# A change to a kernel

A Trainium2 kernel in Tile. Each change is traced through the code before it is run; then its result is given, and at the end why.

## The inputs

From the reference program:

~~~python
D_MODEL = 2048
BATCH = 1
SEQ = 256
DEPTH = 1
D_FF = 5632
EPS = 1e-6
SSM_WIDTH = 1024
SSM_GROUP = 16
SSM_GROUPS = SSM_WIDTH // SSM_GROUP
SSM_STATE = 64
DT_MIN = 1e-3
DT_MAX = 1e-1
N_HEADS = 16
N_KV = 4
HEADS_PER_KV = N_HEADS // N_KV
HEAD_DIM = 64
CMP_LEN = 32
CMP_STRIDE = 16
CMP_HID = 256
SEL_BLOCK = 64
N_SEL = 16
WINDOW = 512
Q_BLOCK = 128
SEL_FORCE = 1e4
NEG_INF = -1e30
N_BUCKETS = 32
MAX_DIST = 1024
Q_COLS = N_HEADS * HEAD_DIM
KV_COLS = N_KV * HEAD_DIM
NSA_GATE_COLS = 3 * N_HEADS
IN_COLS = SSM_WIDTH + Q_COLS + 6 * KV_COLS + NSA_GATE_COLS + 2 * D_MODEL
kernel_name = "hybrid_s5_nsa_macaron_block"
~~~

The reference program's inputs, by name, type and shape:

~~~text
x: float32 [1, 256, 2048]
ffn1_pre_g: float32 [1, 2048]
ffn1_w_gate: float32 [1, 2048, 5632]
ffn1_w_up: float32 [1, 2048, 5632]
ffn1_w_down: float32 [1, 5632, 2048]
ffn1_post_g: float32 [1, 2048]
mix_pre_g: float32 [1, 2048]
w_in: float32 [1, 2048, 7728]
ssm_a_re: float32 [1, 64, 64]
ssm_a_im: float32 [1, 64, 64]
ssm_log_dt: float32 [1, 64]
ssm_b_re: float32 [1, 64, 64, 16]
ssm_b_im: float32 [1, 64, 64, 16]
ssm_c_re: float32 [1, 64, 16, 64]
ssm_c_im: float32 [1, 64, 16, 64]
ssm_d: float32 [1, 1024]
ssm_glu_w1: float32 [1, 1024, 2048]
ssm_glu_w2: float32 [1, 1024, 2048]
cmp_pos: float32 [1, 32, 64]
cmp_k_w1: float32 [1, 2048, 256]
cmp_k_w2: float32 [1, 256, 64]
cmp_v_w1: float32 [1, 2048, 256]
cmp_v_w2: float32 [1, 256, 64]
nsa_w_o: float32 [1, 1024, 2048]
w_out: float32 [1, 2048, 2048]
mix_post_g: float32 [1, 2048]
ffn2_pre_g: float32 [1, 2048]
ffn2_w_gate: float32 [1, 2048, 5632]
ffn2_w_up: float32 [1, 2048, 5632]
ffn2_w_down: float32 [1, 5632, 2048]
ffn2_post_g: float32 [1, 2048]
rel_bias: float32 [32, 16]
~~~

## The kernel

This version passes the check below. Parts that the changes do not touch are left out, as marked.

~~~python
import math
from contextlib import ExitStack, nullcontext
import numpy as np
import concourse.bass as bass
import concourse.tile as tile
from concourse import bacc, mybir
from concourse.bass_utils import run_bass_kernel_spmd
F32 = mybir.dt.float32
F32R = mybir.dt.float32r
I32 = mybir.dt.int32
AF = mybir.ActivationFunctionType
ALU = mybir.AluOpType
AX = mybir.AxisListType
PSUM = bass.MemoryType.PSUM
DRAM = bass.MemoryType.DRAM
D = 2048
DFF = 5632
NT = 2
KD = D // 128
NBD = D // 512
KF = DFF // 128
NBF = DFF // 512
NQ = 8
EPS = 1e-6
NEG = -1e30
FAST_BLOCKS = {"ffn1": range(5, 10), "ffn2": range(1, 10)}
FAST_PAIRS = (1, 3, 5)
DOWN_FAST = (8, 9, 10, 11, 12, 13)
DOWN_MAIN = [0, 1, 2, 3, 8, 4, 9, 5, 6, 10, 7, 11, 14, 15, 12, 16, 13, 17]
DOWN_ORDER = (DOWN_MAIN + [18, 19, 20, 21], DOWN_MAIN)
DOWN_KEPT = (18, 19, 20, 21)
RAW_BUFS = 5
SPLIT_BUFS = 4
AHEAD = 3
WORK_BUFS = 13
ACC_BUFS = 4
LAG = 3
GATE_ORDER = (1, 2, 3, 0)
EARLY_GATES = 3
OPENING = [(0, 0), 1, 2, (0, 1), (1, 0), 3, (0, 2), (1, 1), 4, (0, 3), (1, 2), (1, 3)]
ORDER = {5: 1, 6: 2, 7: 3}
MAGIC = 12582912.0
# ... lines 43 to 47 left out
GELU_C = math.sqrt(2.0 / math.pi)
BUCKET_STARTS = list(range(16)) + [16, 21, 27, 35, 46, 59, 77, 99, 128, 166, 216, 256]
class Stream:
    def __init__(self, tc, pool, items):
        self.nc = tc.nc
        self.tc = tc
        self.rest = None
        self.pool = pool
        self.items = items
        self.loads = [i for i, x in enumerate(items) if x[0] is not None]
        self.sums_pool = None
        self.raw = {}
        self.parts = {}
        self.alloc = {}
        self.rounded = []
        self.pos = 0
        self.loaded = 0
        self.freed = 0
        self.split = 0
    def load(self, n):
        while self.loaded < min(self.freed + RAW_BUFS, len(self.loads)) and self.loads[self.loaded] < n:
            i = self.loads[self.loaded]
            ap, k, c = self.items[i][:3]
            t = self.pool.tile([128, 1024], F32, name="raw", tag="raw", bufs=RAW_BUFS)
            self.nc.sync.dma_start(t[:, : k * c], ap)
            self.raw[i] = t[:, : k * c].rearrange("p (k c) -> p k c", k=k)
            self.loaded += 1
    def _parts(self, r, hl):
        nc = self.nc
        k, c = r.shape[1:]
        h, l = (x[:, : k * c].rearrange("p (k c) -> p k c", k=k) for x in hl)
        with self.behind(self.rounded[-1] if self.rounded else None):
            self.rounded.append(nc.scalar.activation(h, r, AF.Copy).ins)
        with self.behind(self.rest):
            self.rest = nc.vector.tensor_tensor(l, r, h.bitcast(F32), op=ALU.subtract).ins
        return h, l
    def behind(self, ins):
        return nullcontext() if ins is None else self.tc.issue_after(ins)
    def _pair(self):
        return [self.pool.tile([128, 1024], F32R, name=n, tag=n, bufs=SPLIT_BUFS) for n in ("hi", "lo")]
    def _split(self):
        V = self.nc.vector
        i = self.split
        _, k, c, group, kind = self.items[i]
        if kind is None:
            if group is None:
                hl = self._pair()
            elif group in self.alloc:
                t = self.alloc[group]()
                hl = [t[:, :1024], t[:, 1024:]]
            else:
                return False
            self.parts[i] = self._parts(self.raw.pop(i), hl)
            self.freed += 1
        elif kind == 0:
            if self.sums_pool is None:
                return False
            x, y = self.raw[i], self.raw[i + 1]
            self.sums = self.sums_pool.tile([128, 4, 512], F32, name="sums", tag="sums", bufs=1)
            V.tensor_tensor(self.sums[:, 0:2], x, y[:, 1:2].to_broadcast([128, 2, 512]), op=ALU.add)
            self.parts[i] = self._parts(x, self._pair())
        elif kind == 1:
            x, y = self.raw.pop(i - 1), self.raw.pop(i)
            t = self.sums
            V.tensor_tensor(t[:, 2], t[:, 0], x[:, 1], op=ALU.add)
            V.tensor_tensor(t[:, 3], t[:, 2], y[:, 0], op=ALU.add)
            hl = [self.sums_pool.tile([128, 512], F32R, name=n, tag=n, bufs=2) for n in ("hi1", "lo1")]
            self.parts[i] = self._parts(y[:, 0:1], hl)
            self.freed += 2
        else:
            self.parts[i] = self._parts(self.sums[:, 2 * kind - 4:2 * kind - 2], self._pair())
        self.split += 1
        return True
    def next(self):
        i = self.pos
        self.pos += 1
        while self.split < min(i + AHEAD + 1, len(self.items)):
            self.load(i + RAW_BUFS + AHEAD + 1)
            if not self._split():
                break
        self.load(i + RAW_BUFS + AHEAD + 1)
        return self.parts.pop(i)
class Spaces:
    def __init__(self, single, sums):
        self.single, self.sums = single, sums
        self.n = 0
    def tile(self, shape, dtype, name, tag, bufs):
        if name == "sums":
            return self.sums
        self.n += 1
        return self.single[:, (self.n - 1) % 2]
def body(tc, a):
    nc = tc.nc
    V, S, G, T = nc.vector, nc.scalar, nc.gpsimd, nc.tensor
    es = ExitStack()
    cp = es.enter_context(tc.tile_pool(name="const", bufs=1))
    st = es.enter_context(tc.tile_pool(name="stage", bufs=4))
    ap_ = es.enter_context(tc.tile_pool(name="act", bufs=1))
    wk = es.enter_context(tc.tile_pool(name="work", bufs=WORK_BUFS))
    dp = es.enter_context(tc.tile_pool(name="scratch", bufs=1, space=DRAM))
    ps = es.enter_context(tc.tile_pool(name="acc", bufs=ACC_BUFS, space=PSUM))
    xp = es.enter_context(tc.tile_pool(name="xp", bufs=8 - ACC_BUFS, space=PSUM))
    def work(dt=F32):
        return wk.tile([128, 512], dt, name="wk", tag="wk")
    ident = cp.tile([128, 128], F32, name="ident")
    G.memset(ident, 1.0)
    G.affine_select(out=ident, in_=ident, compare_op=ALU.is_equal, fill=0.0, base=0,
                    pattern=[[-1, 128]], channel_multiplier=1)
    mhalf = cp.tile([128, 1], F32, name="mhalf")
    V.memset(mhalf, -0.5)
    S.activation(cp.tile([128, 1], F32, name="ready"), mhalf, AF.Copy)
    items = []
    def queue(ap, first=None, last=None, held=0):
        n = ap.shape[0]
        for i in range(n):
            group = first if first and SPLIT_BUFS <= i < 8 else last if i >= n - held else None
            items.append((ap[i], 2, ap.shape[2] // 2, group, None))
    def queue_fast(ap, first, blocks):
        n = 0
        for nb in range(NBF):
            for q in range(16):
                fast = nb in blocks and q // 2 in FAST_PAIRS
                group = first if SPLIT_BUFS <= n < 8 else None
                items.append((ap[n], 2, 512, group, q % 2 if fast else None))
                n += 1
                if fast and q % 2:
                    items.extend((None, 2, 512, None, kind) for kind in (2, 3))
    def queue_out(ap, order, kept, fast, last):
        n = 0
        for half in range(2):
            for q in order[half]:
                for c in range(2):
                    items.append((ap[n], 2, 512, None, c if q in fast else None))
                    n += 1
                if q in fast:
                    items.extend((None, 2, 512, None, kind) for kind in (2, 3))
        for _ in range(2 * len(kept)):
            items.append((ap[n], 2, 512, last, None))
            n += 1
# ... lines 187 to 193 left out
    queue(a["w_o"])
    queue(a["w_out"], last="l2", held=8)
    queue_fast(a["ffn2_gu"], "f3", FAST_BLOCKS["ffn2"])
    queue_out(a["ffn2_d"], DOWN_ORDER, DOWN_KEPT, DOWN_FAST, "l3")
    stream = Stream(tc, st, items)
    xs = {}
    def load_x(t, c):
        xs[t, c] = work()
        nc.sync.dma_start(xs[t, c], a["x"][t * 128:(t + 1) * 128, c * 512:(c + 1) * 512])
    gains = cp.tile([128, 3, KD], F32, name="gains")
    nc.scalar.dma_start(gains, a["gains"])
# ... lines 205 to 210 left out
    def pump(n=1):
        for _ in range(n):
            if background:
                background.pop(0)()
    def block(lhs, nk, width=512, tick=None, held=0, between=None, behind=None, lag=0):
        acc = [ps.tile([128, 512], F32, name="acc", tag="acc") for _ in range(NT)]
        def products(parts, kk, t):
            wh, wl = parts
            for k in range(wh.shape[1]):
                lh, ll = lhs(t, kk + k)
                o = acc[t][:, :width]
                T.matmul(o, lh, wh[:, k, :], start=kk + k == 0, stop=False)
                T.matmul(o, lh, wl[:, k, :], start=False, stop=False)
                last_product[0] = T.matmul(o, ll, wh[:, k, :], start=False, stop=kk + k == nk - 1).ins
        kk = 0
        kept = []
        late = []
        while kk < nk:
            parts = stream.next()
            products(parts, kk, 0)
            if kk < nk - held:
                late.append((parts, kk))
                if len(late) > lag:
                    products(*late.pop(0), 1)
            else:
                kept.append((parts, kk))
                if late:
                    products(*late.pop(0), 1)
            kk += parts[0].shape[1]
            if tick is not None:
                tick(kk)
        for x in late:
            products(*x, 1)
        if held:
            if between is not None:
                between(acc)
            for n, (parts, k0) in enumerate(kept):
                ins = behind(n) if behind is not None else None
                with tc.issue_after(ins) if ins is not None else nullcontext():
                    products(parts, k0, 1)
        return acc
    def keep(name):
        pool = tc.tile_pool(name=name, bufs=1, reuse_waits="tile")
        pl = pool.__enter__()
        stream.alloc[name] = lambda: pl.tile([128, 2048], F32R, name="kept", tag="kept", bufs=8)
        return pool
    spare = [xp]
    def transpose4(src, cols=128, n=4):
        pool = spare[0]
        p = pool.tile([128, n, 128], F32, name="xp", tag=pool.name)
        for k in range(n):
            last_transpose[0] = T.transpose(p[:, k, :], src[:, k * cols:(k + 1) * cols], ident).ins
        return p
    last_transpose = [None]
    last_product = [None]
    act_h = [None] * NT
    act_l = [None] * NT
    def new_act(t):
        act_h[t] = ap_.tile([128, KD, 128], F32R, name=f"ah{t}", tag=f"ah{t}")
        act_l[t] = ap_.tile([128, KD, 128], F32R, name=f"al{t}", tag=f"al{t}")
    def act(t, kk):
        return act_h[t][:, kk, :], act_l[t][:, kk, :]
    def to_act(nat, t, c, gain):
        p = transpose4(nat)
        if gain is None:
            s = slice(4 * c, 4 * c + 4)
            S.activation(act_h[t][:, s, :], p, AF.Copy, scale=0.25)
            V.scalar_tensor_tensor(act_l[t][:, s, :], p, 0.25, act_h[t][:, s, :].bitcast(F32),
                                   op0=ALU.mult, op1=ALU.subtract)
            return
        for k in range(4):
            kk = 4 * c + k
            g = gains[:, gain, kk:kk + 1]
            S.activation(act_h[t][:, kk, :], p[:, k, :], AF.Copy, scale=g)
            V.scalar_tensor_tensor(act_l[t][:, kk, :], p[:, k, :], g, act_h[t][:, kk, :].bitcast(F32),
                                   op0=ALU.mult, op1=ALU.subtract)
    def square_sum(src, dst):
        j = work()
        S.activation(j, src, AF.Square, accum_out=dst)
    def rms_factor(sums, nm):
        s1 = cp.tile([128, 1], F32, name=nm + "s", tag=nm + "s")
        r = cp.tile([128, 1], F32, name=nm, tag=nm)
        V.tensor_reduce(s1, sums, axis=AX.X, op=ALU.add)
        V.tensor_scalar(s1, s1, 1.0 / D, EPS, op0=ALU.mult, op1=ALU.add)
        G.tensor_tensor(r, s1, mhalf, op=ALU.pow)
        return r
    def stats(nm):
        return [cp.tile([128, 4], F32, name=f"{nm}{t}", tag=f"{nm}{t}") for t in range(NT)]
    class Post:
        def __init__(self, gain_ap, half, resid, dst, nxt, nm):
            self.g, self.half, self.resid, self.dst, self.nxt, self.nm = gain_ap, half, resid, dst, nxt, nm
            self.ss = stats("po" + nm)
            self.tmp = [[None] * 4 for _ in range(NT)]
            self.res = [[None] * 4 for _ in range(NT)]
            self.r = [None] * NT
            self.part = [None] * NT
            self.rn = [None] * NT
            self.moved = [[] for _ in range(NT)]
            self.gb = {}
            self.ssn = stats("pr" + nm) if nxt is not None else None
        def gain(self, nb, pool=None):
            self.gb[nb] = pool.tile([128, 512], F32, name="gb", tag="gb", bufs=2) if pool else work()
            nc.sync.dma_start(self.gb[nb], self.g[0:1, nb * 512:(nb + 1) * 512].partition_broadcast(128))
        def take(self, x, nb, t, pool=None):
            j = pool.tile([128, 512], F32, name="junk", tag="junk", bufs=1) if pool else work()
            S.activation(j, x, AF.Square, accum_out=self.ss[t][:, nb:nb + 1])
            self.tmp[t][nb] = x if pool else work()
            f = 4.0 if self.half else 1.0
            behind = nullcontext()
            if nb == NBD - 2:
                self.part[t] = cp.tile([128, 1], F32, name=f"rs{self.nm}{t}", tag=f"rs{self.nm}{t}")
                V.tensor_reduce(self.part[t], self.ss[t][:, :nb + 1], axis=AX.X, op=ALU.add)
                V.tensor_scalar(self.part[t], self.part[t], f / D, f * EPS, op0=ALU.mult, op1=ALU.add)
            if nb == NBD - 1:
                self.r[t] = cp.tile([128, 1], F32, name=f"rp{self.nm}{t}", tag=f"rp{self.nm}{t}")
                behind = tc.issue_after(V.scalar_tensor_tensor(
                    self.r[t], self.ss[t][:, nb:nb + 1], f / D, self.part[t], op0=ALU.mult, op1=ALU.add).ins)
                G.tensor_tensor(self.r[t], self.r[t], mhalf, op=ALU.pow)
            with behind:
                V.tensor_tensor(self.tmp[t][nb], x, self.gb[nb], op=ALU.mult)
        def load_resid(self, t):
            for c in range(4):
                self.res[t][c] = work()
                nc.sync.dma_start(self.res[t][c], self.resid[t * 128:(t + 1) * 128, c * 512:(c + 1) * 512])
        def steps(self, t):
            if self.nxt is not None:
                new_act(t)
            for c in range(4):
                res = self.res[t][c]
                rs = slice(t * 128, (t + 1) * 128)
                cs = slice(c * 512, (c + 1) * 512)
                h = self.tmp[t][c]
                V.scalar_tensor_tensor(h, h, self.r[t], res, op0=ALU.mult, op1=ALU.add)
                nc.sync.dma_start(self.dst[rs, cs], h)
                if self.nxt is not None:
                    to_act(h, t, c, self.nxt)
                    self.moved[t].append(last_transpose[0])
                yield
            if self.nxt is not None:
                for c in range(4):
                    square_sum(self.tmp[t][c], self.ssn[t][:, c:c + 1])
                self.rn[t] = rms_factor(self.ssn[t], f"rn{self.nm}{t}")
    def run(gen):
        for _ in gen:
            pass
    def project_plain(lhs, nk, post, held, tick=None):
        for nb in range(NBD):
            post.gain(nb)
            if nb < NBD - 1:
                acc = block(lhs, nk, tick=tick)
                post.take(acc[0], nb, 0)
                post.take(acc[1], nb, 1)
            else:
                post.load_resid(0)
                def between(acc):
                    post.take(acc[0], nb, 0)
                    run(post.steps(0))
                    post.load_resid(1)
                def behind(n):
                    c = ORDER.get(n)
                    return post.moved[0][c] if c is not None and post.moved[0] else None
                acc = block(lhs, nk, tick=tick, held=held, between=between, behind=behind)
                post.take(acc[1], nb, 1)
        return post.steps(1)
    def first_block(name, gen):
        pool = keep(name)
        def tick(kk):
            next(gen, None)
        acc = block(act, KD, held=KD, tick=tick, between=lambda acc: run(gen))
        pool.__exit__(None, None, None)
        return acc
    def fast_left(sources, place):
        for i0, n, part in sources:
            def whole(t, j):
                w = work()[:, :n * 128].rearrange("p (n c) -> p n c", n=n)
                x, y = part(t, j)
                V.tensor_tensor(w, x.bitcast(F32), y.bitcast(F32), op=ALU.add)
                return w
# ... lines 389 to 392 left out
            V.tensor_tensor(a12, a12, a11, op=ALU.add)
            for j, x in enumerate((a22, a11, a21, a12)):
                h, l = place(j, i0, n)
                S.activation(h, x, AF.Copy)
                V.tensor_tensor(l, x, h.bitcast(F32), op=ALU.subtract)
    def fast_left_act(pool):
        step = 2 * (FAST_PAIRS[1] - FAST_PAIRS[0])
        def part(t, j):
            ks = slice(2 * FAST_PAIRS[0] + j, 2 * FAST_PAIRS[-1] + j + 1, step)
            return act_h[t][:, ks], act_l[t][:, ks]
        n = len(FAST_PAIRS)
        h, l = (pool.tile([128, 4, n, 128], F32R, name=nm) for nm in ("sh", "sl"))
        fast_left([(0, n, part)], lambda j, i, n: (h[:, j, i:i + n], l[:, j, i:i + n]))
        return lambda j, i: (h[:, j, i], l[:, j, i])
    class Both:
        def __init__(self, own, other, lhs, left, fast):
            self.other, self.lhs, self.left, self.fast = other, lhs, left, fast
            self.o = [[self.bank(own) for _ in range(2)] for _ in range(NT)]
            self.f = None
            self.started = set()
        def bank(self, pool):
            return pool.tile([128, 512], F32, name="bank", tag=pool.name)
        def product(self, key, out, lhs, w, j, last):
            (lh, ll), (wh, wl) = lhs, w
            T.matmul(out, lh, wh[:, j, :], start=key not in self.started, stop=False)
            T.matmul(out, lh, wl[:, j, :], start=False, stop=False)
            last_product[0] = T.matmul(out, ll, wh[:, j, :], start=False, stop=last).ins
            self.started.add(key)
        def half(self, parts, q, t, c, last):
            for j in range(2):
                self.product((t, c), self.o[t][c], self.lhs(t, 2 * q + j), parts, j, last and j == 1)
        def pairs(self, order, after, open_end=False):
            n_fast = sum(q in self.fast for q in order)
            for n, q in enumerate(order):
                if q in self.fast:
                    n_fast -= 1
                    self.fast_pair(q, n_fast == 0)
                else:
                    for c in range(2):
                        parts = stream.next()
                        for t in range(NT):
                            self.half(parts, q, t, c, q == order[-1] and not open_end)
                if n + 1 in after:
                    after[n + 1]()
        def fast_pair(self, q, end):
            if self.f is None:
                self.f = {i: self.bank(self.other) for i in (1, 5, 6, 7)}
            f, o, lhs, product = self.f, self.o, self.lhs, self.product
            i = self.fast.index(q)
            s1, s2, s3, s4 = (self.left(j, i) for j in range(4))
            w = stream.next()
            product(1, f[1], lhs(0, 2 * q), w, 0, end)
            product((0, 1), o[0][1], s4, w, 1, False)
            w = stream.next()
            product((0, 0), o[0][0], lhs(0, 2 * q + 1), w, 0, False)
            w = stream.next()
            product(5, f[5], s1, w, 0, end)
            product(7, f[7], s3, w, 1, end)
            w = stream.next()
            product(6, f[6], s2, w, 0, end)
            product((1, 0), o[1][0], lhs(1, 2 * q + 1), w, 1, False)
            if end:
                q1, w6, c12, c22 = (work() for _ in range(4))
                S.activation(q1, f[1], AF.Copy)
                V.tensor_tensor(w6, f[6], q1, op=ALU.add)
                V.tensor_tensor(c12, f[5], w6, op=ALU.subtract)
                V.tensor_tensor(w6, f[7], w6, op=ALU.add)
                V.tensor_tensor(c22, f[5], w6, op=ALU.subtract)
                self.sums = (q1, c12), (w6, c22)
        def total(self, t, c):
            x = self.sums[t][c]
            V.tensor_tensor(x, self.o[t][c], x, op=ALU.add)
            return x
    def both(left, own, other, after):
        b = Both(own, other, act, left, FAST_PAIRS)
        b.pairs(range(8), {FAST_PAIRS[-1] + 2: after})
        c = [[b.total(t, j) for j in range(2)] for t in range(NT)]
        return (c[0][0], c[1][0]), (c[0][1], c[1][1])
    def project(lhs, order, kept, fast, left, post, banks, pool, after):
        for half in range(2):
            nbs = (2 * half, 2 * half + 1)
            for nb in nbs:
                post.gain(nb, pool)
            b = Both(*banks, lhs, left, fast)
            spare[0] = banks[1]
            b.pairs(order[half], after[half], open_end=half == 1)
            if half == 0:
                for t in range(NT):
                    for c, nb in enumerate(nbs):
                        post.take(b.total(t, c), nb, t, pool)
                banks = banks[::-1]
        post.load_resid(0)
        held = []
        for c, nb in enumerate(nbs):
            for q in kept:
                parts = stream.next()
                held.append((parts, q, c))
                b.half(parts, q, 0, c, q == kept[-1])
            post.take(b.total(0, c), nb, 0, pool)
        run(post.steps(0))
        post.load_resid(1)
        for n, (parts, q, c) in enumerate(held):
            m = ORDER.get(n)
            ins = post.moved[0][m] if m is not None and post.moved[0] else None
            with tc.issue_after(ins) if ins is not None else nullcontext():
                b.half(parts, q, 1, c, q == kept[-1])
            if q == kept[-1]:
                post.take(b.total(1, c), nbs[c], 1, pool)
        spare[0] = xp
        return post.steps(1)
    def ffn(name, rr, gen, post, last, tables=False):
        g0 = first_block(name, gen) if gen is not None else opening(name)
        pools = []
        def open_pool(nm):
            pools.append(tc.tile_pool(name=nm, bufs=1, reuse_waits="tile"))
            return pools[-1].__enter__()
        hp = first_pool = open_pool("hTa")
        pre = [None]
        if tables:
            pre[0] = tc.tile_pool(name="pre", bufs=1, reuse_waits="tile")
            with tc.issue_after(stream.rounded[9]):
                s5_tables(pre[0].__enter__())
        hT = []
        pend = []
        def tick(kk):
            if kk == 8 and pend:
                pend.pop()()
            pump(1 + (kk % 8 == 0))
        def finish(nb, hs):
            def f():
                nonlocal hp
                if nb == 8:
                    hp = open_pool("hTb")
                x = hp.tile([128, NT, 2, 4, 128], F32R, name="hT", tag="hT", bufs=3 if nb >= 8 else 8)
                hT.append(x)
                for t in range(NT):
                    p = transpose4(hs[t])
                    S.activation(x[:, t, 0], p, AF.Copy)
                    V.tensor_tensor(x[:, t, 1], p, x[:, t, 0].bitcast(F32), op=ALU.subtract)
            return f
        fast = FAST_BLOCKS["ffn1" if tables else "ffn2"]
        left = fp = None
        for nb in range(NBF):
            if nb in fast:
                def after(nb=nb):
                    if nb == fast[-1]:
                        fp.__exit__(None, None, None)
                        stream.sums_pool = None
                    if pend:
                        pend.pop()()
# ... lines 543 to 546 left out
            else:
                g = g0 if nb == 0 else block(act, KD, tick=tick)
                def tick_u(kk, nb=nb):
                    nonlocal left, fp
                    pump(1 + (kk % 8 == 0))
                    if nb + 1 == fast[0] and kk == (16 if tables else 4):
                        if tables:
                            pump(len(background))
                            pre[0].__exit__(None, None, None)
                        fp = tc.tile_pool(name="fast", bufs=1, reuse_waits="tile")
                        stream.sums_pool = fp.__enter__()
                        left = fast_left_act(stream.sums_pool)
                u = block(act, KD, tick=tick_u)
            hs = []
            for t in range(NT):
                sg = work()
                h = work()
                S.activation(sg, g[t], AF.Silu, scale=rr(t))
                V.scalar_tensor_tensor(h, u[t], rr(t), sg, op0=ALU.mult, op1=ALU.mult)
                hs.append(h)
            pend.append(finish(nb, hs))
        def lhs(t, kk):
            x = hT[kk // 4]
            return x[:, t, 0, kk % 4, :], x[:, t, 1, kk % 4, :]
        stream.alloc[last] = lambda: first_pool.tile(
            [128, NT, 2, 4, 128], F32R, name="hT", tag="hT", bufs=8).rearrange("p t h k c -> p (t h k c)")
        spaces = [ap_.tile([128, KD, 128], F32R, name=n, tag=n) for n in ("ah0", "al0", "ah1", "al1")]
        sums = spaces[1].bitcast(F32).rearrange("p (j k) c -> p j (k c)", j=4)
        stream.sums_pool = Spaces(spaces[0][:, :8].rearrange("p (j k) c -> p j (k c)", j=2), sums)
        n0 = DOWN_FAST[0] // 2
        def source(i, n):
            x = hT[n0 + i // 2]
            ks = lambda j: slice(2 * (i % 2) + j, 2 * (i % 2) + 2 * n, 2)
            return i, n, lambda t, j: (x[:, t, 0, ks(j)], x[:, t, 1, ks(j)])
        def place(j, i, n):
            if j == 2:
                return source(i, n)[2](1, 0)
            j = min(j, 2)
            if i == 5:
                return spaces[0][:, 8 + j:9 + j], spaces[0][:, 11 + j:12 + j]
            return tuple(x[:, 3 * i + j:3 * i + 3 * n - 2 + j:3] for x in spaces[2:])
        def dleft(j, i):
            return tuple(x[:, 0] for x in place(j, i, 1))
        gp = open_pool("gain")
        fast_left([source(0, 2)], place)
        gen2 = project(lhs, DOWN_ORDER, DOWN_KEPT, DOWN_FAST, dleft, post, (xp, ps), gp,
                       ({2: pend.pop(), 4: lambda: fast_left([source(2, 2)], place),
                         6: lambda: fast_left([source(4, 1), source(5, 1)], place)}, {}))
        stream.sums_pool = None
        for p in reversed(pools):
            p.__exit__(None, None, None)
        return gen2
    ar = cp.tile([128, 32], F32, name="ar")
    ai2 = cp.tile([128, 2, 32], F32, name="ai2")
    cor = cp.tile([128, 32], F32, name="cor")
    coi2 = cp.tile([128, 2, 32], F32, name="coi2")
    a4r2 = cp.tile([128, 2, 32], F32, name="a4r2")
    a4i2 = cp.tile([128, 2, 32], F32, name="a4i2")
    def s5_params():
# ... lines 606 to 643 left out
        S.activation(t1, t3, AF.Sin)
        S.activation(t2, t3, AF.Sin, scale=0.5)
        tt(t2, t2, t2, op=ALU.mult)
        ts(t2, t2, -2.0, None, op0=ALU.mult)
# ... lines 648 to 667 left out
        yr, yi = w2[:, 1, :], w2[:, 2, :]
        for step in range(2):
            orr = yr if step == 0 else a4r2[:, 0, :]
            oi = yi if step == 0 else a4i2[:, 1, :]
            tt(t0, xr, xr, op=ALU.mult)
            tt(t1, xi, xi, op=ALU.mult)
# ... lines 674 to 679 left out
    def bc(x, ct, two):
        x = x[:, :, 4 * ct:4 * ct + 4] if two else x[:, 4 * ct:4 * ct + 4].unsqueeze(1).to_broadcast([128, 2, 4])
        return x.unsqueeze(3).to_broadcast([128, 2, 4, 32])
    in_dram = dp.tile([8, 128, 1024], F32, name="s5in")
    out_dram = dp.tile([8, 128, 1536], F32, name="s5out")
    def s5_tables(sp_):
        dsk = sp_.tile([128, 8], F32, name="dsk")
        nc.scalar.dma_start(dsk, a["ssm_d"])
        hzs = [sp_.tile([128, 4, 128], F32, name=f"hz{i}") for i in range(2)]
        for z in hzs:
            G.memset(z, 0.0)
        fold = sp_.tile([128, 32], F32, name="fold")
# ... lines 692 to 694 left out
        t12 = sp_.tile([128, 2, 2, 4, 32], F32, name="t12")
        t1, t2 = t12[:, 0], t12[:, 1]
        state = {}
        def loads(ct):
            for nm in ("b", "c"):
                w = sp_.tile([128, 2, 4, 32], F32, name="ld", tag="ld" + nm, bufs=1)
                nc.scalar.dma_start(w.rearrange("p r q c -> p (r q c)"), a["ssm_" + nm][ct])
                state[nm] = w
            state["bd"] = sp_.tile([128, 2, 4, 4, 32], F32, name="bd")
            state["gb"] = sp_.tile([128, 2, 4, 5, 32], F32, name="gb")
            b0, bd, gb = state["b"], state["bd"], state["gb"]
            V.tensor_tensor(t1, b0, bc(cor, ct, False), op=ALU.mult)
            V.tensor_tensor(t2, b0[:, ::-1], bc(coi2, ct, True), op=ALU.mult)
            V.tensor_tensor(bd[:, :, :, 3, :], t1, t2, op=ALU.add)
            V.tensor_copy(gb[:, 0, :, 0, :], state["c"][:, 0])
            V.tensor_scalar(gb[:, 1, :, 0, :], state["c"][:, 1], -1.0, None, op0=ALU.mult)
        def b_power(ct, j):
            bd = state["bd"]
            src = bd[:, :, :, j + 1, :]
            V.tensor_tensor(t1, src, bc(ar, ct, False), op=ALU.mult)
            V.tensor_tensor(t2, src[:, ::-1], bc(ai2, ct, True), op=ALU.mult)
            V.tensor_tensor(bd[:, :, :, j, :], t1, t2, op=ALU.add)
        def c_power(ct, k):
            gb = state["gb"]
            src = gb[:, :, :, k - 1, :]
            V.tensor_tensor(t1, src, bc(ar, ct, False), op=ALU.mult)
            V.tensor_tensor(t2, src[:, ::-1], bc(ai2, ct, True), op=ALU.mult)
            V.tensor_tensor(gb[:, :, :, k, :], t1, t2, op=ALU.subtract)
        def into(ct):
            bt = sp_.tile([128, 2, 512], F32, name="bt")
            for r in range(2):
                p = transpose4(state["bd"][:, r].rearrange("p q j c -> p (q j c)"))
                S.activation(bt[:, r], p, AF.Copy)
            nc.scalar.dma_start(in_dram[ct], bt.rearrange("p r s -> p (r s)"))
        def out_of(ct):
            bd, gb = state["bd"], state["gb"]
            hz = hzs[ct % 2]
            hp = xp.tile([128, 4, 32], F32, name="xp", tag="xp")
            for q in range(4):
                for r in range(2):
                    T.matmul(hp[32 * q:32 * q + 32], bd[:, r, q, 3, :],
                             gb[:, r, q, 0:4, :], start=r == 0, stop=r == 1, tile_position=(0, 32 * q))
            hs = sp_.tile([128, 4, 32], F32, name="hs")
            V.scalar_tensor_tensor(hs[:, 0, :], fold, dsk[:, ct:ct + 1], hp[:, 0, :], op0=ALU.mult, op1=ALU.add)
# ... lines 739 to 744 left out
            for r in range(2):
                nc.scalar.dma_start(od[:, r], gb[:, r, :, 1:5, :].rearrange("p q k c -> p q (k c)"))
            nc.scalar.dma_start(od[:, 2], hz)
        start = stream.rounded[7]
        def at_start(f):
            with tc.issue_after(start):
                f()
        background.append(lambda: at_start(s5_params))
        background.append(bias_table)
        for ct in range(8):
            background.append(lambda ct=ct: loads(ct) if ct else at_start(lambda: loads(0)))
            for j in (2, 1, 0):
                background.append(lambda ct=ct, j=j: b_power(ct, j))
            background.append(lambda ct=ct: into(ct))
            for k in range(1, 5):
                background.append(lambda ct=ct, k=k: c_power(ct, k))
            background.append(lambda ct=ct: out_of(ct))
    rb_one = dp.tile([16, 384], F32, name="rb_one")
    rb_dram = dp.tile([128, 16 * 384], F32, name="rb")
# ... lines 764 to 776 left out
    h1 = dp.tile([256, D], F32, name="h1")
    h2 = dp.tile([256, D], F32, name="h2")
    sig_dram = dp.tile([256, D - 512], F32, name="sig")
    def mixer(name, rr, gen, post, last):
        acc0 = first_block(name, gen)
        es_mix = ExitStack()
        mp = es_mix.enter_context(tc.tile_pool(name="mix", bufs=1, reuse_waits="tile"))
        yth = mp.tile([128, 8, 256], F32R, name="yth")
        ytl = mp.tile([128, 8, 256], F32R, name="ytl")
        qs = mp.tile([128, NQ, 2, 256], F32R, name="qs")
        kh = mp.tile([128, 2, 2, 2, 256], F32R, name="kh")
        kl = mp.tile([128, 2, 2, 2, 256], F32R, name="kl")
        for hf in range(2):
            G.memset(kl[64 - 64 * hf:128 - 64 * hf, :, hf].bitcast(F32), 0.0)
        vN = mp.tile([128, NT, 512], F32, name="vN")
        gates = [mp.tile([128, 48], F32, name=f"gates{t}") for t in range(NT)]
        def tick(kk):
            pump()
        def natural(acc, t, n=512):
            w = work()
            S.activation(w[:, :n], acc[t][:, :n], AF.Copy, scale=rr(t))
            return w
        ssm = tc.tile_pool(name="ssm", bufs=1, reuse_waits="tile")
        sm = ssm.__enter__()
        urel = sm.tile([128, 8, 4, 64], F32, name="urel")
        st8 = sm.tile([128, 2, 32, 65], F32, name="st8")
        G.memset(st8[:, :, :, 0], 0.0)
        for b in range(2):
            acc = acc0 if b == 0 else block(act, KD)
            for t in range(NT):
                p = transpose4(natural(acc, t))
                for q in range(4):
                    x = p[32 * q:32 * q + 32].rearrange("p c (n j) -> p c j n", j=4)
                    for j in range(4):
# ... lines 811 to 813 left out
                        else:
                            S.activation(o, x[:, :, j, :], AF.Copy)
        def table(src, n):
            w = sm.tile([128, 1536], F32, name="tab", tag="tab", bufs=2)
            nc.scalar.dma_start(w[:, :n], src)
            return w
        def s5_in(ct):
            bt = table(in_dram[ct], 1024)[:, :1024].rearrange("p (r q s) -> p r q s", r=2, q=4)
            sp = xp.tile([128, 2, 4, 64], F32, name="xp", tag="xp")
            for r in range(2):
                for q in range(4):
                    T.matmul(sp[:, r, q, :], bt[:, r, q, :], urel[:, ct, q, :], start=True, stop=True)
            S.activation(st8[:, :, 4 * ct:4 * ct + 4, 1:65], sp, AF.Copy)
        def scan(n0, n1):
            for n in range(n0, n1):
                w = sm.tile([128, 2, 2, 32], F32, name="sc", tag="sc", bufs=2)
                x = st8[:, :, :, n]
                y = st8[:, :, :, n + 1]
                G.tensor_tensor(w[:, 0], x, a4r2, op=ALU.mult)
                G.tensor_tensor(w[:, 1], x[:, ::-1], a4i2, op=ALU.mult)
                G.tensor_tensor(y, y, w[:, 0], op=ALU.add)
                G.tensor_tensor(y, y, w[:, 1], op=ALU.add)
        yps = []
        def s5_out(ct):
            tab = table(out_dram[ct], 1536).rearrange("p (r q k) -> p r q k", r=3, q=4)
            if ct % 2 == 0:
                yps.append(xp.tile([128, 2, 2, 128], F32, name="xp", tag="xp"))
            for qh in range(2):
                for r in range(3):
                    for q2 in range(2):
                        q = 2 * qh + q2
                        T.matmul(yps[-1][64 * q2:64 * q2 + 64, ct % 2, qh, :],
                                 st8[:, r, 4 * ct + q, 0:64] if r < 2 else urel[:, ct, q, :],
                                 tab[:, r, q, :], start=r == 0, stop=r == 2, tile_position=(0, 64 * q2))
        def s5_gelu(cp2):
            yp = yps.pop(0)
            yw, y2 = work(), work()
            S.activation(yw, yp.rearrange("p a b (i c) -> p i a b c", i=4), AF.Copy)
            gelu2(yw, y2)
            p = transpose4(yw).rearrange("p i (q n) -> p i q n", q=2)
            ks = slice(2 * cp2, 2 * cp2 + 2)
            oh, ol = (x[:, ks].rearrange("p q (n i) -> p i q n", i=4) for x in (yth, ytl))
            S.activation(oh, p, AF.Copy, scale=0.5)
            V.scalar_tensor_tensor(ol, p, 0.5, oh.bitcast(F32), op0=ALU.mult, op1=ALU.subtract)
        def gelu2(y, t):
            S.activation(t, y, AF.Square)
            V.tensor_scalar(t, t, GELU_C * 0.044715, GELU_C, op0=ALU.mult, op1=ALU.add)
            V.tensor_tensor(t, t, y, op=ALU.mult)
            S.activation(t, t, AF.Tanh)
            V.scalar_tensor_tensor(y, t, 1.0, y, op0=ALU.add, op1=ALU.mult)
        for ct in range(8):
            background.append(lambda ct=ct: s5_in(ct))
        for n0 in range(0, 64, 4):
            background.append(lambda n0=n0: scan(n0, n0 + 4))
        def readout(c2):
            with tc.issue_after(last_product[0]):
                for ct in (2 * c2, 2 * c2 + 1):
                    s5_out(ct)
        acc = block(act, KD, tick=tick)
        for t in range(NT):
            p = transpose4(natural(acc, t))
            ts = slice(t * 128, (t + 1) * 128)
            for hf in range(2):
                own, other = (slice(64 * o, 64 * o + 64) for o in (hf, 1 - hf))
# ... lines 878 to 906 left out
        def gate(ab_acc):
            sg = []
            for t in range(NT):
                sg.append(work())
                S.activation(sg[t], ab_acc[t], AF.Tanh, scale=rh[t])
            return sg
        def sig_place(nb, t):
            return sig_dram[t * 128:(t + 1) * 128, (nb - 1) * 512:nb * 512]
        def gate_b(nb):
            sg = gate(block(act, KD, tick=tick))
            if nb:
                for t in range(NT):
                    nc.sync.dma_start(sig_place(nb, t), sg[t])
            return sg
        for i, nb in enumerate(GATE_ORDER[:EARLY_GATES]):
# ... lines 922 to 929 left out
        nsa = tc.tile_pool(name="nsa", bufs=1, reuse_waits="tile")
        npl = nsa.__enter__()
        tb = npl.tile([128, 16, 256], F32, name="tb")
        nc.scalar.dma_start(tb, bass.AP(tensor=rb_dram.tensor, offset=rb_dram.offset + 127,
                                        ap=[[16 * 384 - 1, 128], [384, 16], [1, 256]]))
        t31 = npl.tile([128, 1], F32, name="t31")
        G.memset(t31, 1.0)
        G.affine_select(out=t31, in_=t31, compare_op=ALU.is_ge, fill=0.0, base=-31,
                        pattern=[[0, 1]], channel_multiplier=1)
        pos = npl.tile([128, 16], F32, name="pos")
        nc.scalar.dma_start(pos, a["cmp_pos"])
        w2c = npl.tile([128, 2, 2, 64], F32, name="w2c")
# ... lines 942 to 944 left out
        kcT = npl.tile([128, 4, 2, 16], F32R, name="kcT")
        G.memset(kcT.bitcast(F32), 0.0)
        vcN = npl.tile([128, 4, 64], F32, name="vcN")
        G.memset(vcN, 0.0)
        pcT = [npl.tile([128, 4, 128], F32, name=f"pcT{t}") for t in range(NT)]
        def four():
            return npl.tile([128, 1024], F32, name="four", tag="four", bufs=4)
        flats = []
        hps = []
        def flatten(w):
            flats.append(four()[:, :960].rearrange("p (k g i) -> p k g i", k=16, g=4))
            k0 = kvc[w]
            src = bass.AP(tensor=k0.tensor, offset=k0.offset, ap=[list(k0.ap[0]), [1, 16], [128, 4], [8, 15]])
            G.tensor_tensor(flats[w], src, pos.unsqueeze(2).unsqueeze(3).to_broadcast([128, 16, 4, 15]), op=ALU.add)
        def hidden(c):
            wt = [four().rearrange("p (k m) -> p k m", k=4) for _ in range(2)]
            for w in range(2):
                nc.scalar.dma_start(wt[w], a["cmp_w1"][w, c])
            if not hps:
                hps.append(xp.tile([128, 256], F32, name="xp", tag="xp"))
            for k in range(4):
                for w in range(2):
                    T.matmul(hps[0][64 * w:64 * w + 60], flats[w][:, 4 * c + k].rearrange("p g i -> p (g i)"),
                             wt[w][:, k, :], start=c == 0 and k == 0, stop=c == 3 and k == 3,
                             tile_position=(0, 64 * w))
        def compressed():
            hw = npl.tile([128, 512], F32, name="two", tag="two", bufs=1)
# ... lines 972 to 981 left out
            kp = xp.tile([128, 2, 16], F32, name="xp", tag="xp")
# ... lines 983 to 991 left out
            vp = xp.tile([128, 64], F32, name="xp", tag="xp")
# ... lines 993 to 997 left out
        def cmp_branch(t):
# ... lines 999 to 1005 left out
            sp = xp.tile([128, 16, 2, 16], F32, name="xp", tag="xp")
# ... lines 1007 to 1026 left out
        def probs(pr, t, hf):
# ... lines 1028 to 1031 left out
            sp = xp.tile([128, 2, 256], F32, name="xp", tag="xp")
            if hf == 0:
                pieces[pr, t] = four().rearrange("p (h b s) -> p h b s", h=2, b=2)
            P = pieces[pr, t][:, hf]
            sx = npl.tile([128, 4], F32, name="sx", tag="sx", bufs=4)
# ... lines 1037 to 1049 left out
        def values(pr, t):
            aa, j = pr // 4, pr % 4
            op = xp.tile([128, 128], F32, name="xp", tag="xp")
            PP = pieces.pop((pr, t))
# ... lines 1054 to 1056 left out
            for hf, _ in halves:
                p = xp.tile([128, 2, 2, 128], F32, name="xp", tag="xp")
# ... lines 1059 to 1091 left out
        for nb in GATE_ORDER[EARLY_GATES:]:
            sg_b = gate_b(nb)
        def ylhs(t, kk):
            return yth[:, kk, t * 128:(t + 1) * 128], ytl[:, kk, t * 128:(t + 1) * 128]
        def olhs(t, kk):
            return qs[:, kk, 0, t * 128:(t + 1) * 128], qs[:, kk, 1, t * 128:(t + 1) * 128]
        ya = []
        for nb in range(NBD):
# ... lines 1100 to 1115 left out
        def tick2(kk):
            if kk == 4 and pend:
                pend.pop()()
        for nb in range(NBD):
# ... lines 1120 to 1129 left out
            def fin(nb=nb, w2=w2):
                for t in range(NT):
                    to_act(w2[t], t, nb, None)
# ... lines 1133 to 1140 left out
    def rr_half(r, nm):
        h = cp.tile([128, 1], F32, name=nm, tag=nm)
        V.tensor_scalar(h, r, 0.5, None, op0=ALU.mult)
        return h
    ss0 = stats("ss0")
    r0 = [None] * NT
    def opening(name):
        for t in range(NT):
            new_act(t)
        def lhs(t, kk):
            c = kk // 4
            if t == 0 and kk % 4 == 2:
                if c < 3:
                    to_act(xs[0, c + 1], 0, c + 1, 0)
                to_act(xs[1, c], 1, c, 0)
            return act(t, kk)
        to_act(xs[0, 0], 0, 0, 0)
        pool = keep(name)
        acc = block(lhs, KD, lag=LAG)
        with tc.issue_after(stream.rounded[9]):
            for t in range(NT):
                for c in range(4):
                    square_sum(xs[t, c], ss0[t][:, c:c + 1])
                r0[t] = rms_factor(ss0[t], f"r0{t}")
        pool.__exit__(None, None, None)
        return acc
# ... lines 1167 to 1173 left out
def _tiles(w, width=512):
    k, n = w.shape
    w = w.reshape(k // 256, 2, 128, n // width, width)
    return np.ascontiguousarray(w.transpose(3, 0, 2, 1, 4)).reshape(-1, 128, 2 * width)
def _merge(parts, nb):
    parts = [p.reshape(nb, -1, 128, 1024) for p in parts]
    return np.ascontiguousarray(np.concatenate(parts, axis=1)).reshape(-1, 128, 1024)
def _pairs(w, blocks):
    w = w.reshape(NBF, 2, 8, 128, 2, 512).copy()
    for nb in blocks:
        x = w[nb].transpose(1, 0, 2, 3, 4).copy()
        for q in FAST_PAIRS:
            b11, b21, b12, b22 = (x[q, c, :, k].copy() for c in range(2) for k in range(2))
            x[q, 0, :, 0], x[q, 0, :, 1], x[q, 1, :, 0], x[q, 1, :, 1] = b11, b22, b21, b12
        w[nb] = x.reshape(w[nb].shape)
    return np.ascontiguousarray(w).reshape(-1, 128, 1024)
def _halves(w, order, kept, fast):
    w = w.reshape(NBD, -1, 128, 2, 512)
    out = []
    for half in range(2):
        for q in order[half]:
            x, y = w[2 * half, q], w[2 * half + 1, q]
            if q in fast:
                x, y = np.stack([x[:, 0], y[:, 1]], axis=1), np.stack([x[:, 1], y[:, 0]], axis=1)
            out += [x, y]
    out += [w[2 + c, q] for c in range(2) for q in kept]
    return np.ascontiguousarray(np.stack(out)).reshape(-1, 128, 1024)
def _block_diag(x):
    z = np.zeros((8, 2, 64, 4, 2, 16), x.dtype)
    x = x.reshape(8, 4, 2, 64, 16)
    for gp in range(2):
        z[:, gp, :, :, gp, :] = x[:, :, gp].transpose(0, 2, 1, 3)
    return z.reshape(8, 128, 4, 32)
# ... lines 1207 to 1220 left out
    ssm, q, kc, vc, ks, vs, kw, vw, gn, ga, gb = (w[:, cut[j]:cut[j + 1]] for j in range(11))
# ... lines 1222 to 1242 left out
        axis=2)).reshape(8, 128, 256)
# ... lines 1244 to 1251 left out
def kernel(**inputs):
    nc = bacc.Bacc("TRN2", target_bir_lowering=False, num_devices=1)
    arrays = {f"in_{k}": v for k, v in layout(inputs).items()}
    a = {k[3:]: nc.dram_tensor(k, v.shape, mybir.dt.from_np(v.dtype), kind="ExternalInput").ap()
         for k, v in arrays.items()}
    a["out"] = nc.dram_tensor("out", (256, D), F32, kind="ExternalOutput").ap()
    with tile.TileContext(nc, schedule_with_timeline_sim=True) as tc:
        body(tc, a)
    r = run_bass_kernel_spmd(nc, [arrays], core_ids=[0])
    return np.asarray(r.results[0]["out"]).reshape(1, 256, D)
~~~

## The check

Each version is built for the chip and then run in the instruction-level simulator with its race detector on. The run must end, and the outputs must be finite and agree with the reference within bounds. A version can fail by a data race, a semaphore race, a deadlock, NaN or inf, wrong values, a read of memory that it has not written, or a refusal by the build. The simulator fills memory that was never written with NaN and refuses most reads of bytes that still belong to an earlier tile. Tile gives a tile its slot at its first write; tiles of one tag take their slots in the order in which the code first writes them, while other ready work may be reordered; a deadlock over slots is found when the kernel is built.

## Change 1, to the kernel above

~~~diff
--- before.py
+++ after.py
@@ -295,7 +295,7 @@
         G.tensor_tensor(r, s1, mhalf, op=ALU.pow)
         return r
     def stats(nm):
-        return [cp.tile([128, 4], F32, name=f"{nm}{t}", tag=f"{nm}{t}") for t in range(NT)]
+        return [cp.tile([128, 5], F32, name=f"{nm}{t}", tag=f"{nm}{t}") for t in range(NT)]
     class Post:
         def __init__(self, gain_ap, half, resid, dst, nxt, nm):
             self.g, self.half, self.resid, self.dst, self.nxt, self.nm = gain_ap, half, resid, dst, nxt, nm
@@ -328,6 +328,41 @@
                 G.tensor_tensor(self.r[t], self.r[t], mhalf, op=ALU.pow)
             with behind:
                 V.tensor_tensor(self.tmp[t][nb], x, self.gb[nb], op=ALU.mult)
+        def take_last(self, halves, t, pool):
+            nb = NBD - 1
+            f = 4.0 if self.half else 1.0
+            j = pool.tile([128, 512], F32, name="junk", tag="junk", bufs=1)
+            for i, total in enumerate(halves):
+                x, cs = total()
+                S.activation(j[:, cs], x[:, cs], AF.Square, accum_out=self.ss[t][:, nb + i:nb + i + 1])
+            r = self.r[t] = cp.tile([128, 1], F32, name=f"rp{self.nm}{t}", tag=f"rp{self.nm}{t}")
+            for i, y in enumerate((self.part[t], r)):
+                ins = V.scalar_tensor_tensor(y, self.ss[t][:, nb + i:nb + i + 1], f / D, self.part[t],
+                                             op0=ALU.mult, op1=ALU.add).ins
+            G.tensor_tensor(r, r, mhalf, op=ALU.pow)
+            self.tmp[t][nb] = x
+            with tc.issue_after(ins):
+                V.tensor_tensor(x, x, self.gb[nb], op=ALU.mult)
+        def last_steps(self, t):
+            late = []
+            rs = slice(t * 128, (t + 1) * 128)
+            for c in range(4):
+                h, res = self.tmp[t][c], self.res[t][c]
+                step = 512 if c in (1, 2) else 256
+                for k in range(0, 512, step):
+                    ks = slice(k, k + step)
+                    dst = self.dst[rs, c * 512 + k:c * 512 + k + step]
+                    if c == 0:
+                        S.activation(h[:, ks], h[:, ks], AF.Copy, scale=self.r[t])
+                        G.tensor_tensor(h[:, ks], h[:, ks], res[:, ks], op=ALU.add)
+                        late.append((dst, h[:, ks]))
+                    else:
+                        V.scalar_tensor_tensor(h[:, ks], h[:, ks], self.r[t], res[:, ks],
+                                               op0=ALU.mult, op1=ALU.add)
+                        nc.sync.dma_start(dst, h[:, ks])
+                yield
+            for x in late:
+                nc.scalar.dma_start(*x)
         def load_resid(self, t):
             for c in range(4):
                 self.res[t][c] = work()
@@ -463,6 +498,19 @@
             x = self.sums[t][c]
             V.tensor_tensor(x, self.o[t][c], x, op=ALU.add)
             return x
+        def last_half(self, parts, q, t, c):
+            wh, wl = parts
+            out, x = self.o[t][c], self.sums[t][c]
+            def part(cs):
+                for j in range(2):
+                    self.product((t, c), out[:, cs], self.lhs(t, 2 * q + j), (wh[:, :, cs], wl[:, :, cs]), j, j == 1)
+            def total(cs):
+                V.tensor_tensor(x[:, cs], out[:, cs], x[:, cs], op=ALU.add)
+                return x, cs
+            halves = [slice(0, 256), slice(256, 512)]
+            for cs in halves:
+                part(cs)
+            return [lambda cs=cs: total(cs) for cs in halves]
     def both(left, own, other, after):
         b = Both(own, other, act, left, FAST_PAIRS)
         b.pairs(range(8), {FAST_PAIRS[-1] + 2: after})
@@ -494,12 +542,15 @@
         for n, (parts, q, c) in enumerate(held):
             m = ORDER.get(n)
             ins = post.moved[0][m] if m is not None and post.moved[0] else None
+            if post.nxt is None and n == len(held) - 1:
+                post.take_last(b.last_half(parts, q, 1, c), 1, pool)
+                continue
             with tc.issue_after(ins) if ins is not None else nullcontext():
                 b.half(parts, q, 1, c, q == kept[-1])
             if q == kept[-1]:
                 post.take(b.total(1, c), nbs[c], 1, pool)
         spare[0] = xp
-        return post.steps(1)
+        return post.last_steps(1) if post.nxt is None else post.steps(1)
     def ffn(name, rr, gen, post, last, tables=False):
         g0 = first_block(name, gen) if gen is not None else opening(name)
         pools = []
~~~

### Trace

1. The hunks in order.
 - `stats` now makes `[128, 5]` F32 tiles instead of `[128, 4]`, in pool `cp` (bufs=1), for every caller: `ss0`, each `"po"+nm` and each `"pr"+nm`.
 - `Post.take_last` is new. It touches `self.ss[t]` columns 3 and 4, tag `junk`, `self.part[t]`, a `cp` tile `rp{nm}{t}` and `self.gb[3]`.
 - `Post.last_steps` is new. It touches `tmp`, `res`, the ScalarE, GpSimd and VectorE queues, and output DMAs on sync and scalar.
 - `Both.last_half` is new. It splits the last product group of bank `o[1][1]` into columns 0:256 and 256:512.
 - `project` calls these where `post.nxt is None`, on the last held entry, and returns `last_steps(1)`.

2. Accumulation flags in `last_half`. `held` has 2 × 4 = 8 entries, so n = 7 is the last, with q = 21 and c = 1. The key is `(1, 1)`. Does a half-width matmul with `start=True` clear the bank? `product` uses `start=key not in self.started`, and `(1, 1)` was added by earlier non-fast pairs, such as q = 0 of `DOWN_MAIN`. Start is therefore False on all 12 matmuls (2 halves × 2 j × 3). The Trainium skill's PSUM page says that a matmul without `first_mm` adds where the bit is set, and earlier full-width products set the bits of all 512 columns. The sums are right. `stop` falls on j = 1 of each half, and the same page gives `last_mm` no effect.

3. Coverage and shapes. `wh[:, :, cs]` is `[128, 2, 256]`, and `wh[:, j, :]` is then `[128, 256]`, matching `out[:, cs]`. Both `part` calls are issued before the first `total`, so no product is traced after the first read of the bank. PE write and VectorE read of one bank across engines are ordered by Tile. No collision follows.

4. `take_last` arithmetic, with f = 4 or 1. The first trip totals columns 0:256 and writes `ss[1][:, 3:4]`. The second totals 256:512 and writes `ss[1][:, 4:5]`. Then i = 0 gives `part = ss[3]·f/D + part`, and i = 1 gives `r = ss[4]·f/D + part`. Was `part[1]` written before? `take(b.total(1, 0), 2, 1, pool)` runs at n = 3, where nb = NBD − 2 = 2, and writes it from `ss[:, :3]` with the EPS term. The result is the full mean square plus EPS. The in-place use of `part` is elementwise on `[128, 1]`, and the same-engine dependency is one Tile records. `G.tensor_tensor(r, r, mhalf, op=ALU.pow)` has SBUF operands only.

5. `x` after the loop is `self.sums[1][1]`, a full 512-wide work tile whose two halves are both summed. Its multiply by `gb[3]` comes after both Square reads in program order. `gb[3]` was written by `post.gain(3, pool)` in half 1. This place is sound.

6. `last_steps` for t = 1. With c = 0 the step is 256. ScalarE scales `h[:, ks]` by `r`, GpSimd adds `res`, and both operands are SBUF. `late` gets two entries. With c = 1 and 2 there is one trip of 512, and with c = 3 two trips of 256. The destination columns run 0:256, 256:512, 512:1024, 1024:1536, 1536:1792 and 1792:2048, so all 2048 are covered once. `res[1][c]` is written by `load_resid(1)` before the held loop. The late DMAs read `h` of c = 0 after the fourth yield, and they go out only if the generator is exhausted. Its final caller is in lines left out. `run` loops to exhaustion, and nothing printed suggests otherwise.

7. `junk` has bufs=1. The new tile follows that of `take` at n = 3, whose Square read precedes on the same engine. The two column halves of the new tile are disjoint. No slot cycle appears.

8. The width of `stats`. Space is a few bytes per tile, so that is no concern. Which readers take the whole tile? `take` reads `self.ss[t][:, :nb + 1]` and `self.ss[t][:, nb:nb + 1]`, which are explicit slices. `rms_factor(sums, nm)`, however, does `V.tensor_reduce(s1, sums, axis=AX.X, op=ALU.add)` on whatever it is handed, with no slice.

9. Callers of `rms_factor` are followed. In `opening`: `for c in range(4): square_sum(xs[t, c], ss0[t][:, c:c + 1])`, then `r0[t] = rms_factor(ss0[t], f"r0{t}")`. The trips c = 0, 1, 2, 3 write columns 0 to 3, and `square_sum` writes only its `dst` column through `accum_out`. `ss0[t]` is now `[128, 5]`, so the reduce reads 20 bytes per partition while 16 are written. Column 4 (bytes 16 to 19) has no writer.

10. Could something else fill column 4? `stats` itself only calls `cp.tile` and issues no memset. `take_last` writes column 4 of `self.ss` only, never of `ss0` or `ssn`. The `cp` pool is open for the whole kernel, and each of these tiles has its own tag with bufs=1, so no earlier tile's values stand there legitimately. Lines 205 to 210 and 1167 to 1173 are left out. Since `ss0 = stats("ss0")` and `opening` are both printed and the diff adds no memset there, a hidden write to a fifth column would have been out of bounds in the passing code.

11. `Post.steps` has the same fault: `square_sum(..., self.ssn[t][:, c:c + 1])` for c in 0..3, then `rms_factor(self.ssn[t], ...)` on five columns. It comes later than `opening`.

12. Consequence in `opening`: the reduce takes four sums plus a word never written, which the simulator holds as NaN. That gives `s1` = NaN, then `r0` = NaN through `pow`, and every `rr(t)` scale in ffn1 would carry it. The read itself comes first, on every schedule.

13. Weighing. The arithmetic of the new tail in `project` holds up on the printed lines. The widened `stats` tile does not: `rms_factor` certainly reads column 4 of `ss0[0]`, which nothing writes, long before the new tail runs. The fault is a read of unwritten memory, and NaN is what it would spread if it were only noticed downstream. The forecast is a failure on that read, with NaN as the nearest alternative label.

Verdict before the run: it reads memory that it has not written, or goes out of bounds (chance of passing: 3 in 100).

### Result

The version read memory that it had not written, or went out of bounds.

~~~text
RuntimeError: Attempt to read data for sbuf tensor ss00_121 (id: 28) accessed memory that's partially uninitialized
~~~

## Why change 1 failed

Another version passed the same check. Against the failing version:

~~~diff
--- before.py
+++ after.py
@@ -290,7 +290,7 @@
     def rms_factor(sums, nm):
         s1 = cp.tile([128, 1], F32, name=nm + "s", tag=nm + "s")
         r = cp.tile([128, 1], F32, name=nm, tag=nm)
-        V.tensor_reduce(s1, sums, axis=AX.X, op=ALU.add)
+        V.tensor_reduce(s1, sums[:, :NBD], axis=AX.X, op=ALU.add)
         V.tensor_scalar(s1, s1, 1.0 / D, EPS, op0=ALU.mult, op1=ALU.add)
         G.tensor_tensor(r, s1, mhalf, op=ALU.pow)
         return r
@@ -499,18 +499,12 @@
             V.tensor_tensor(x, self.o[t][c], x, op=ALU.add)
             return x
         def last_half(self, parts, q, t, c):
-            wh, wl = parts
+            self.half(parts, q, t, c, True)
             out, x = self.o[t][c], self.sums[t][c]
-            def part(cs):
-                for j in range(2):
-                    self.product((t, c), out[:, cs], self.lhs(t, 2 * q + j), (wh[:, :, cs], wl[:, :, cs]), j, j == 1)
             def total(cs):
                 V.tensor_tensor(x[:, cs], out[:, cs], x[:, cs], op=ALU.add)
                 return x, cs
-            halves = [slice(0, 256), slice(256, 512)]
-            for cs in halves:
-                part(cs)
-            return [lambda cs=cs: total(cs) for cs in halves]
+            return [lambda cs=cs: total(cs) for cs in (slice(0, 256), slice(256, 512))]
     def both(left, own, other, after):
         b = Both(own, other, act, left, FAST_PAIRS)
         b.pairs(range(8), {FAST_PAIRS[-1] + 2: after})
~~~

The message names `ss00_121`, the statistics tile made by `ss0 = stats("ss0")` for t = 0. The change made every such tile `[128, 5]`. In `opening`, `square_sum(xs[t, c], ss0[t][:, c:c + 1])` runs for c = 0 to 3 and writes columns 0 to 3, 16 bytes of 20 per partition. Then `rms_factor(ss0[t], f"r0{t}")` runs `V.tensor_reduce(s1, sums, axis=AX.X, op=ALU.add)` over all five columns, and column 4 has no writer. The simulator reports the tile as "partially uninitialized".

The deciding rule is the check's own, on memory never written, and the message states it. In the passing kernel the same reduce was safe because the tile had exactly four columns.

Hunk 1 of the repair, `sums[:, :NBD]` with NBD = 2048 // 512 = 4, limits the reduce to the written columns. That cures it: the sum is again the four block sums, for `ss0` and for `ssn`. Hunk 2 restores full-width products and does not touch this read.

A chip would be harmed too: by the code, whatever bytes stand in column 4 enter the sum and so the scale `r0`.

The trace in hindsight. Steps 8 and 9 decided it: the unsliced `sums` in `rms_factor`, then four written columns against five read, 16 bytes of 20. The message names the very tile of step 9. Step 11 rightly finds the same fault in `ssn`, which the passing version also lacks, since both go through `rms_factor`. Step 6 leaned on a left-out caller for the exhaustion of `last_steps`, and step 2 accepted the half-width matmuls; the passing version keeps `last_steps`, so the first doubt is settled for the simulator, while the half-width products are gone from it and were not run past this failure.

To carry over. When a change widens a shared scratch tile for one new user, find every reader that takes the tile without a slice, and check that each of its callers writes the added columns.
